# A change to a kernel

A Trainium2 kernel in Tile. Each change is traced through the code before it is run; then its result is given, and at the end why.

## The inputs

From the reference program:

~~~python
D_MODEL = 1024
BATCH = 1
SEQ = 256
DEPTH = 1
SSM_GROUP = 16
SSM_STATE = 64
SSM_WIDTH = D_MODEL // 2
SSM_GROUPS = SSM_WIDTH // SSM_GROUP
HEAD_DIM = 64
N_HEADS = D_MODEL // HEAD_DIM
N_KV = N_HEADS // 4
HPG = N_HEADS // N_KV
ATTN_WIDTH = N_HEADS * HEAD_DIM
KV_WIDTH = N_KV * HEAD_DIM
CMP_BLOCK = 32
CMP_STRIDE = 16
CMP_HIDDEN = 4 * HEAD_DIM
SLC_BLOCK = 64
SLC_TOPK = 16
WINDOW = 512
Q_CHUNK = 64
FORCED_SCORE = 1e4
IN_WIDTH = ATTN_WIDTH + 6 * KV_WIDTH + 3 * N_HEADS + SSM_WIDTH + 2 * D_MODEL
N_GROUPS = 4
EXP_PER_GROUP = 8
N_EXPERTS = N_GROUPS * EXP_PER_GROUP
TOPK_IN_GROUP = 2
D_EXPERT = D_MODEL // 4
MOE_BLOCK = 128
EPS = 1e-6
NEG = -1e30
GRID_W = 64
CTX_LEN = 256
NA_HEADS = 8
NA_WIN_R = 8
NA_WIN_C = 16
GQA_HEADS = 8
GQA_KV_HEADS = 2
Q_BLOCK = 128
ROPE_THETA = 10000.0
N_EXPERTS_2 = 32
TOP_K = 4
D_FF = D_MODEL
SWIGLU_LIMIT = 7.0
SWIGLU_ALPHA = 1.702
EXPERT_BLOCK = 128
NORM_EPS = 1e-6
NA_WIDTH = NA_HEADS * HEAD_DIM
IN_COLS = sum(IN_SPLITS)
def setup_inputs(seed=0):
    out = dict(first_inputs(seed))
    for name, value in second_inputs(seed + 1).items():
        if name != "x":
            out[name + "_2"] = value
    return out
def setup_inputs(seed=0):
    import zlib
    import numpy as np
    out = dict(_drawn_inputs(seed))
    spreads = {}
    factors = {'ada_b': 2.86,
     'norm1_g': 8.0,
     'ssm_lam_re': 8.0,
     'ssm_lam_im': 3.211,
     'ssm_log_dt': 3.302,
     'ssm_b_re': 4.525,
     'ssm_b_im': 6.224,
     'ssm_c_re': 5.281,
     'ssm_c_im': 4.282,
     'nsa_cmp_pos': 8.0,
     'norm2_g': 2.701,
     'moe_b_group': 8.0,
     'moe_b_expert': 7.041,
     'g_pre_mix_2': 2.766,
     'g_post_ffn_2': 4.008,
     'rpb_2': 4.691,
     'g_qnorm_2': 4.212,
     'g_knorm_2': 6.384,
     'b_router_2': 3.074,
     'b_gu_2': 8.0,
     'b_dn_2': 8.0}
    for name, (base, spread) in spreads.items():
        noise = np.random.default_rng([zlib.crc32(name.encode()), seed]).standard_normal(out[name].shape)
        drawn = base * np.exp(spread * noise) if base else spread * noise
        out[name] = __import__('jax').numpy.asarray(drawn.astype(out[name].dtype))
    for name, factor in factors.items():
        out[name] = (out[name] * factor).astype(out[name].dtype)
    return out
~~~

## The kernel

This version passes the check below. Parts that the changes do not touch are left out, as marked.

~~~python
import math
from collections import deque
from contextlib import ExitStack
import numpy as np
import concourse.bass as bass
import concourse.bacc as bacc
import concourse.tile as tile
from concourse import mybir
from concourse.bass import ds
from concourse.bass_utils import run_bass_kernel_spmd
F32 = mybir.dt.float32
I32 = mybir.dt.int32
# ... lines 13 to 15 left out
AX = mybir.AxisListType
PSUM = bass.MemoryType.PSUM
P = 128
D = 1024
# ... lines 20 to 70 left out
        self.tiles = {}
# ... lines 72 to 75 left out
    def add(self, pool, n, until=None):
# ... lines 77 to 105 left out
def _body(tc, nc, a, off, es, stop, dump):
    V, S, G, PE = nc.vector, nc.scalar, nc.gpsimd, nc.tensor
    cst = es.enter_context(tc.tile_pool(name="cst", bufs=1, reuse_waits="tile"))
    psum = es.enter_context(tc.tile_pool(name="psum", bufs=1, space=PSUM))
    sm = es.enter_context(tc.tile_pool(name="sm", bufs=4, reuse_waits="tile"))
    def ps(tag, bufs, name=None):
# ... lines 112 to 214 left out
    ring = Ring(nc.sync, pieces)
    ringp = es.enter_context(tc.tile_pool(name="ring", bufs=5, reuse_waits="tile"))
    x1 = cst.tile([P, 2, D], F32, name="x1")
# ... lines 218 to 225 left out
    pp = stp.enter_context(tc.tile_pool(name="pp", bufs=1, side="right", reuse_waits="tile"))
# ... lines 227 to 237 left out
    cx = pp.tile([P, 2, D], F32, name="cx")
# ... lines 239 to 297 left out
        pt = mmps()
# ... lines 299 to 315 left out
        S.activation(th, src, AF.Tanh, scale=0.5)
        h = sm.tile([P, 8], F32, name="hx")
        V.tensor_scalar(h, src, 0.5, None, op0=ALU.mult)
# ... lines 319 to 329 left out
    def mod_rows(key, lhs, pool=None):
        w = ring.get(key).rearrange("p (c f) -> p c f", c=8)
        pt = mmps()
# ... lines 333 to 337 left out
        S.copy(rows, pt)
        return rows
    def pick(pt, h, rows, sel=None):
# ... lines 341 to 350 left out
        pt = trps()
# ... lines 352 to 368 left out
    def expand(cols, dst, space=mmps):
        dv = dst.rearrange("q (p c) -> q c p", c=8)
        for h in range(2):
            pt = space()
            for c in range(4):
                PE.matmul(pt[:, P * c:P * c + P], bcast(cols[:, 4 * h + c:4 * h + c + 1], [P, P]), ident, start=True, stop=True)
            S.copy(dv[:, 4 * h:4 * h + 4], pt.rearrange("q (c p) -> q c p", c=4))
# ... lines 376 to 387 left out
    def rstd_from(ss, dst):
        V.tensor_tensor(ss[:, 0:1], ss[:, 0:1], ss[:, 1:2], op=ALU.add)
        V.tensor_scalar(ss[:, 0:1], ss[:, 0:1], 1.0 / D, 1e-6, op0=ALU.mult, op1=ALU.add)
        G.tensor_tensor(dst, ss[:, 0:1], mhalf, op=ALU.pow)
    def transposed(xn, dst, scale=None, shift=None):
        xv = xn.rearrange("t n (p c) -> t n c p", c=8)
        for cp in range(4):
# ... lines 395 to 398 left out
            if scale is None:
                S.copy(dst[:, 2 * cp:2 * cp + 2, :], pt.rearrange("p (c t) -> p c t", c=2))
# ... lines 401 to 411 left out
    def exact_exp(dst, src, shape, tag):
        def tl(nm, dt=F32):
            return pp.tile(shape, dt, name=f"{tag}_{nm}")
        y, kk, f, q, ki = tl("y"), tl("k"), tl("f"), tl("q"), tl("ki", I32)
# ... lines 416 to 425 left out
        V.tensor_tensor(q, q, f, op=ALU.mult)
        V.tensor_scalar(kk, kk, 127.0, None, op0=ALU.add)
        V.tensor_copy(ki, kk)
        V.tensor_scalar(ki, ki, 23, None, op0=ALU.logical_shift_left)
        V.scalar_tensor_tensor(dst, q, 1.0, ki.bitcast(F32), op0=ALU.add, op1=ALU.mult)
    def sincos(sin_dst, cos_dst, turns, tmp):
        V.tensor_scalar(tmp, turns, MAGIC, -MAGIC, op0=ALU.add, op1=ALU.add)
        V.tensor_tensor(turns, turns, tmp, op=ALU.subtract)
        tp = float(np.float32(2 * math.pi) * np.float32(1 - 2.0 ** -23))
        S.activation(sin_dst, turns, AF.Sin, scale=tp)
        V.scalar_tensor_tensor(tmp, turns, -1.0, turns, op0=ALU.mult, op1=ALU.max)
        S.activation(cos_dst, tmp, AF.Sin, scale=-tp, bias=halfpi[:tmp.shape[0]])
# ... lines 438 to 476 left out
    def scan_weights():
# ... lines 478 to 490 left out
        for j in range(2):
# ... lines 492 to 494 left out
            S.copy(BT[:, :, j, :], pt.rearrange("p (b q) -> p b q", b=4))
# ... lines 496 to 510 left out
    pt = trps()
# ... lines 512 to 514 left out
    g2 = mod_rows(("ada", 1, 0), cs, pp)
# ... lines 516 to 519 left out
    pick(pt1, 0, g2)
# ... lines 521 to 526 left out
    def proj_T(w, c0, pt, o=0, x=None, n=8):
# ... lines 528 to 530 left out
    def proj(w, c0, ncol, pt, n_t, x=None):
# ... lines 532 to 540 left out
    for b in range(4):
# ... lines 542 to 544 left out
        if b % 2 == 1:
            S.copy(uT[:, b - 1:b + 1, :], pt.rearrange("p (b t) -> p b t", b=2))
# ... lines 547 to 561 left out
        V.tensor_scalar(sq, sq, 0.044715, 1.0, op0=ALU.mult, op1=ALU.add)
        V.tensor_tensor(sq, sq, src, op=ALU.mult)
        S.activation(sq, sq, AF.Tanh, scale=math.sqrt(2.0 / math.pi))
        V.tensor_scalar(sq, sq, 0.5, 0.5, op0=ALU.mult, op1=ALU.add)
        V.tensor_tensor(dst, sq, src, op=ALU.mult)
    def scan_block(b):
        py = ps("o", 1)
# ... lines 569 to 597 left out
    def project_kv(br):
        w = wv("kv%d" % (br + 1))
        pt = mmps()
# ... lines 601 to 603 left out
        for s in range(2):
            (S.copy if s else V.tensor_copy)(kz[64 * s:64 * s + 64, br].rearrange("p (g s) t -> p s g t", g=2)[:, s],
                                             pv[64 * s:64 * s + 64])
        pt = mmps()
# ... lines 608 to 610 left out
        S.copy(vt[:, :, br, :], pt.rearrange("p (n f) -> p n f", n=2))
        ring.done()
    def project_q(gp):
        w = wv(("q", gp))
        for i2 in range(2):
# ... lines 616 to 622 left out
            S.copy(qT[:, 4 * gp + 2 * i2:4 * gp + 2 * i2 + 2, :], pt.rearrange("p (b t) -> p b t", b=2))
# ... lines 624 to 633 left out
    pt = trps()
# ... lines 635 to 646 left out
    msc = psn.tile([P, D], F32, tag="st0", name="msc")
    w = wv("kv0")
    for kv in range(2):
        pt = mmps()
# ... lines 651 to 653 left out
        for gp in range(2):
            for s in range(2):
                for r in range(2):
                    (S.copy if r else V.tensor_copy)(kx[64 * r:64 * r + 64, kv, 2 * gp + s, :], pv[64 * s:64 * s + 64, gp, r, :])
# ... lines 658 to 677 left out
    pt = trps()
# ... lines 679 to 681 left out
    S.copy(hT2[:, :, :P], pt[:, :T].rearrange("p (c q) -> p c q", c=2))
    pt = trps()
# ... lines 684 to 691 left out
    pt = trps()
# ... lines 693 to 701 left out
    pt = mmps()
# ... lines 703 to 706 left out
    V.tensor_scalar(gts, gts, 0.5, 0.5, op0=ALU.mult, op1=ALU.add)
# ... lines 708 to 719 left out
    for n in range(2):
        pt = ps("sc", 2)
# ... lines 722 to 729 left out
        V.tensor_reduce(mx, pn, axis=AX.X, op=ALU.max)
# ... lines 731 to 733 left out
        V.tensor_reduce(su, pn, axis=AX.X, op=ALU.add)
# ... lines 735 to 739 left out
    for g2 in range(2):
        pt = trps()
        for gg in range(2):
            for n in range(2):
                PE.transpose(pt[:, 256 * gg + 128 * n:256 * gg + 128 * n + 128],
                             pcm[:, n, 4 * (2 * g2 + gg):4 * (2 * g2 + gg) + 4, :].rearrange("p h n -> p (h n)"), ident)
        S.copy(pcT[:, 2 * g2:2 * g2 + 2, :], pt.rearrange("p (g t) -> p g t", g=2))
    attnT = pm.tile([P, 8, T], F32, name="attnT")
    for blk in range(8):
        gp, i = divmod(blk, 4)
        po = ps("o", 1)
        for s in range(2):
# ... lines 752 to 754 left out
            for br in range(2):
# ... lines 756 to 775 left out
                S.copy(eT, pt2[:, :384])
# ... lines 777 to 809 left out
        pt = mmps()
# ... lines 811 to 814 left out
        V.tensor_scalar(th, th, 0.5, 0.5, op0=ALU.mult, op1=ALU.add)
# ... lines 816 to 820 left out
        pt = mmps()
# ... lines 822 to 826 left out
    g1b = sta.enter_context(tc.tile_pool(name="pg1", bufs=1, reuse_waits="tile")).tile([P, D], F32, name="g1b")
# ... lines 828 to 852 left out
    nx1 = cst.tile([1, 8], I32, name="nx1")
    big1 = cst.tile([1, 1], I32, name="big1")
    def rs(shape, name, dt=F32):
        return pr.tile(shape, dt, name=name)
    def token_columns(n, xr):
        xv = x1[:, n].rearrange("t (p c) -> t c p", c=8)
        for h in range(2):
# ... lines 860 to 862 left out
            (S.copy if h else V.tensor_copy)(xr[:, 4 * h:4 * h + 4, :], pt.rearrange("p (c t) -> p c t", c=4))
    def logits(xr, wA):
        F = wA.shape[2]
        pt = mmps()
# ... lines 867 to 872 left out
        pt = trps()
# ... lines 874 to 889 left out
        pt = mmps()
# ... lines 891 to 949 left out
    def extra_blocks1():
        V.tensor_copy(cnt1, pcnt1)
        V.tensor_reduce(qm, cnt1[0:1, :].rearrange("p (q e) -> p q e", e=4), axis=AX.X, op=ALU.max)
        V.tensor_scalar(qm, qm, 1.0, -1.0, op0=ALU.max, op1=ALU.add)
        V.tensor_copy(nx1, qm)
        V.tensor_scalar(nx1, nx1, 5, None, op0=ALU.arith_shift_right)
        V.tensor_reduce(big1, nx1, axis=AX.X, op=ALU.max)
# ... lines 957 to 964 left out
    acc = p1.tile([P, 2, D], F32, name="acc")
    g2b = p1.tile([P, D], F32, name="g2b")
    pw1 = w1s.enter_context(tc.tile_pool(name="pw1", bufs=1, reuse_waits="tile"))
# ... lines 968 to 978 left out
    def gather1(q, slots, tag, sT=None, between=None):
# ... lines 980 to 1005 left out
        pt = trps()
# ... lines 1007 to 1010 left out
        S.copy(sT, pt[:, :T].rearrange("p (c s) -> p c s", c=2))
# ... lines 1012 to 1027 left out
    def turn1(act, aT):
        pt = trps()
# ... lines 1030 to 1032 left out
        S.copy(aT, pt[:, :T].rearrange("p (c s) -> p c s", c=2))
    def down1(q, aT, sT, first, tag, each=None):
        pds = []
        for h in range(2):
            pd = mmps() if not tag else trps() if h else xps()
            pds.append(pd)
            for c in range(2):
                for j in range(4):
                    w = ring.get(("dn1", 4 * q + j // 2 * 2)).rearrange("p (j c f) -> p j c f", j=2, c=2)
                    PE.matmul(pd[32 * j:32 * j + 32, :], aT[:, c, 32 * j:32 * j + 32], w[:, j % 2, c, 512 * h:512 * h + 512],
# ... lines 1043 to 1067 left out
    def head_norm(pv, nh, grow, dst, pool, tag, scale=1.0):
# ... lines 1069 to 1071 left out
        V.tensor_reduce(ss, sq, axis=AX.X, op=ALU.add)
# ... lines 1073 to 1077 left out
    def ctx0():
        w = wv(("ctx", 0))
        for b2 in range(2):
# ... lines 1081 to 1083 left out
            S.copy(kac[:, 2 * b2:2 * b2 + 2, :], pt.rearrange("p (b t) -> p b t", b=2))
        ring.done()
    def ctx1():
        w = wv(("ctx", 1))
        for n in range(2):
            pt = mmps()
            proj(w, 0, 512, pt, n, x=hcT)
            S.copy(vac[:, n], pt)
        ring.done()
    def ctx2():
        w = ring.get(("ctx", 2))[:, :2048].rearrange("p (c f) -> p c f", c=8)
        for n in range(2):
            pt = mmps()
            proj(w, 0, 256, pt, n, x=hcT)
            S.copy(vbc[:, n], pt[:, P:T])
# ... lines 1099 to 1102 left out
            S.copy(kbc[:, P * n:P * n + P], pt[:, :P])
        ring.done()
    def beyond1():
        more = nc.values_load(big1, min_val=0, max_val=7, skip_runtime_bounds_check_because="at most 256 tokens")
        with tc.If(more > 1):
            with tc.tile_pool(name="pf1", bufs=1, side="right", reuse_waits="tile") as pf:
# ... lines 1109 to 1111 left out
                for n in range(2):
                    hTf = pw1.tile([P, 8, P], F32, tag="xTx", name="hTf")
                    all_tokens(pf.tile([P, 2 * D], F32, tag="wg", name="xnf")[:, :D], rstd2, A2, sh2[:, :, 0], n, hTf)
                    with tc.For_i(0, 32, 1) as e:
                        for f in range(2):
                            wg = pf.tile([P, 8, 2, P], F32, tag="wg", name="wg")
                            wd = pf.tile([P, D], F32, tag="wd", name="wd")
# ... lines 1119 to 1130 left out
                            S.copy(avT, pt[:, :P])
                            for h in range(2):
                                pd = mmps()
                                PE.matmul(pd, avT, wd[:, 512 * h:512 * h + 512], start=True, stop=True)
                                o = acc[:, n, 512 * h:512 * h + 512]
                                gd = pf.tile([P, 512], F32, tag="fgd", name="fgd")
                                V.tensor_tensor(gd, pd, g2b[:, 512 * h:512 * h + 512], op=ALU.mult)
# ... lines 1138 to 1147 left out
    for q in range(8):
        if q == 2:
# ... lines 1150 to 1152 left out
            pcx = cxo.enter_context(tc.tile_pool(name="pcx", bufs=1, side="right", reuse_waits="tile"))
            kac = pcx.tile([P, 4, T], F32, tag="kac", name="kac")
            vac = pcx.tile([P, 2, 512], F32, tag="vac", name="vac")
            kvbc = pcx.tile([P, 2, T], F32, tag="kvbc", name="kvbc")
# ... lines 1157 to 1162 left out
        if q == 5:
            fgb = phc.tile([P, 2, D], F32, tag="hc", name="fgb")[:, 0]
# ... lines 1165 to 1167 left out
        sTx = pw1.tile([P, 2, P], F32, tag="sTx", name="sTx")
        nv = nc.values_load(nx1[0:1, q:q + 1], min_val=0, max_val=7, skip_runtime_bounds_check_because="at most 256 tokens")
        def extras():
            with tc.If(nv > 0):
                turn1(act1(up1(q, gather1(q, iota[:, 32:64], "x", sTx)[0], "x"), "x"), aTx)
        if q > 0:
            extras()
        act = act1(up1(q, xT, "", True) if q else pg[0], "")
        if q == 0:
            extras()
# ... lines 1178 to 1180 left out
        aT = pw1.tile([P, 2, P], F32, tag="aT", name="aT")
        turn1(act, aT)
        if q < 7:
            down1(q, aT, sT, q == 0, "")
        with tc.If(nv > 0):
            down1(q, aTx, sTx, False, "x")
        if q == 7:
            down1(q, aT, sT, False, "", finish_half)
# ... lines 1189 to 1196 left out
    for n in range(2):
        V.tensor_tensor(ssq[:, n, 0:1], ssq[:, n, 0:1], ssq[:, n, 1:2], op=ALU.add)
        V.tensor_scalar(rr[:, n, 0:1], ssq[:, n, 0:1], 1.0 / D, 1e-6, op0=ALU.mult, op1=ALU.add)
        V.tensor_scalar(rr[:, n, 1:2], ssq[:, n, 2:3], ssq[:, n, 3:4], 1.0 / D, op0=ALU.add, op1=ALU.mult)
# ... lines 1201 to 1238 left out
    for b2 in range(2):
        pt = mmps()
        for b in range(2):
            proj_T(w, 128 * (2 * b2 + b), pt, 256 * b, x=hT)
        S.copy(kaT[:, 2 * b2:2 * b2 + 2, :], pt.rearrange("p (b t) -> p b t", b=2))
# ... lines 1244 to 1248 left out
        pt = mmps()
# ... lines 1250 to 1257 left out
    for n in range(2):
        pt = mmps()
        proj(w, 0, 512, pt, n, x=hT)
        S.copy(va[:, n], pt)
# ... lines 1262 to 1281 left out
    for n in range(2):
        pt = mmps()
        proj(w, 0, 256, pt, n, x=hT)
        S.copy(vb[:, n], pt[:, P:T])
# ... lines 1286 to 1294 left out
        pt = mmps()
        proj(w, 0, 512, pt, n, x=hT)
# ... lines 1297 to 1303 left out
    def heads_to_columns():
        for n in range(2):
            pt = trps()
            PE.transpose(pt[:, :P], krs[n].rearrange("p h d -> p (h d)"), ident)
            for s in range(2):
                S.copy(kbz[64 * s:64 * s + 64, s, P * n:P * n + P], pt[64 * s:64 * s + 64, :P])
        for n in range(2):
# ... lines 1311 to 1313 left out
            S.copy(qbT[:, :, P * n:P * n + P], pt.rearrange("p (i t) -> p i t", i=4))
# ... lines 1315 to 1317 left out
    def finish(e, su, n, vals, out, s):
        V.reciprocal(su, su)
        V.tensor_scalar(e, e, su, None, op0=ALU.mult)
# ... lines 1321 to 1324 left out
        S.copy(eT, pt2)
        for j in range(4):
            PE.matmul(out, vals[j], eT[:, P * j:P * j + P], start=(j == 0), stop=(j == 3), tile_position=(0, 64 * s))
    def att_a(b):
        po = ps("o", 1)
        for s in range(2):
            h = 2 * b + s
            for n in range(2):
# ... lines 1333 to 1341 left out
                V.tensor_reduce(mx[:, 1:2], pt[:, T:], axis=AX.X, op=ALU.max)
# ... lines 1343 to 1348 left out
                vals = [(va if j < 2 else vac)[:, j % 2, 64 * h:64 * h + 64] for j in range(4)]
                finish(e, su[:, 0:1], n, vals, po[64 * s:64 * s + 64, P * n:P * n + P], s)
        V.tensor_copy(oaT[:, b, :].rearrange("p (n t) -> p n t", n=2), backwards(po[:, :T].rearrange("p (n t) -> p n t", n=2)))
    def att_b(b):
        po = ps("o", 1)
        for s in range(2):
            h = 2 * b + s
            g, i = divmod(h, 4)
            for n in range(2):
# ... lines 1358 to 1363 left out
                V.tensor_reduce(mx[:, 0:1], pt, axis=AX.X, op=ALU.max)
# ... lines 1365 to 1382 left out
    gtb = pk.tile([P, D], F32, name="gtb")
# ... lines 1384 to 1414 left out
    y = pk.tile([P, 2, D], F32, name="y2")
# ... lines 1416 to 1421 left out
    xrs = [pcx.tile([P, 8, P], F32, tag=("kac", "vac")[n], name="xr2") for n in range(2)]
    w = wv(("wo2", 0))
    w_ = wv(("wo2", 1))
    def mixed2(n, j, between=None):
        pt = mmps()
        for c in range(8):
            PE.matmul(pt, sg[:, c, 128 * n:128 * n + 128], (w, w_)[j][:, c, :], start=(c == 0), stop=(c == 7))
            if c == 4 and between is not None:
                between()
        V.tensor_tensor(y[:, n, 512 * j:512 * j + 512], pt, gtb[:, 512 * j:512 * j + 512], op=ALU.mult)
        S.activation(ps("o", 1), pt, AF.Square, accum_out=ssy[:, n, j:j + 1])
    def added2(n):
        rstd_from(ssy[:, n], ry[:, n:n + 1])
        for h in range(2):
            o = slice(512 * h, 512 * h + 512)
            V.scalar_tensor_tensor(x1[:, n, o], y[:, n, o], ry[:, n:n + 1], x1[:, n, o], op0=ALU.mult, op1=ALU.add)
            square_half(ss4, n, h)
    mixed2(0, 0)
    mixed2(1, 0)
    ring.done()
    mixed2(0, 1)
    added2(0)
    mixed2(1, 1, lambda: token_columns(0, xrs[0]))
    ring.done()
    lt = logits(xrs[0], wA2)
    rstd_from(ss4[:, 0], r4[:, 0:1])
    added2(1)
    token_columns(1, xrs[1])
    rstd_from(ss4[:, 1], r4[:, 1:2])
    b2s.close()
    if stop == "x3":
        nc.sync.dma_start(dump["x1"], x1)
        return
    ringx = es.enter_context(tc.tile_pool(name="ringx", bufs=NR3, reuse_waits="tile"))
    ring.add(ringx, NR3)
    p2 = es.enter_context(tc.tile_pool(name="p2", bufs=1, reuse_waits="tile"))
    acc = phc.tile([P, 2, D], F32, tag="hc", name="acc2")
    W2 = p2.tile([P, 2, 32], F32, name="W2")
    posm2 = p2.tile([P, 2, 32], F32, name="posm2")
    cnt2 = p2.tile([P, 32], F32, name="cnt2")
    nx2 = p2.tile([1, 32], I32, name="nx2")
    bgu = pcx.tile([P, 512], F32, tag="kvbc", name="bgu")
    bdn = p2.tile([64, 512], F32, name="bdn")
    G.dma_start(bgu, a["b_gu_2"][0].rearrange("e (q f) -> (e q) f", q=4))
    G.dma_start(bdn, a["b_dn_2"][0].rearrange("e (q f) -> (e q) f", q=2))
    r2 = es.enter_context(ExitStack())
    pr = r2.enter_context(tc.tile_pool(name="pr2", bufs=1, side="right", reuse_waits="tile"))
    lg2 = pr.tile([P, 2, 32], F32, name="lg2")
    M2 = pr.tile([P, 2, 32], F32, name="M2")
    t8s = []
    ohs = sm.tile([P, 512], F32, tag="modrows", bufs=1, name="oh4")[:, :256].rearrange("p (n k e) -> p n k e", n=2, k=4)
    for n in range(2):
        t8 = pr.tile([P, 8], F32, tag="u8", bufs=2, name="u8")
        i8 = pr.tile([P, 8], U32, tag="j8", bufs=2, name="j8")
        f8 = pr.tile([P, 8], F32, tag="f8", bufs=2, name="f8_")
        oh = ohs[:, n]
        if n:
            lt = logits(xrs[1], wA2)
        V.scalar_tensor_tensor(lg2[:, n], lt, r4[:, n:n + 1], cb2, op0=ALU.mult, op1=ALU.add)
        V.max(t8, lg2[:, n])
        V.max_index(i8, t8, lg2[:, n])
        V.tensor_copy(f8, i8)
        V.tensor_tensor(oh, bcast(iota[:, None, 0:32], [P, 4, 32]), bcast(f8[:, 0:4, None], [P, 4, 32]), op=ALU.is_equal)
        V.tensor_reduce(M2[:, n], oh.rearrange("p k e -> p e k"), axis=AX.X, op=ALU.add)
        t8s.append(t8)
    pcnt2 = slots_of(M2, posm2)
    def weights2():
        for n in range(2):
            t8, oh = t8s[n], ohs[:, n]
            sc = pr.tile([P, 8], F32, tag="sc8", bufs=2, name="sc8")
            V.tensor_scalar(sc[:, 5:6], t8[:, 0:1], -1.0, None, op0=ALU.mult)
            S.activation(sc[:, 0:4], t8[:, 0:4], AF.Exp, bias=sc[:, 5:6], accum_out=sc[:, 4:5])
            V.reciprocal(sc[:, 4:5], sc[:, 4:5])
            V.tensor_scalar(sc[:, 0:4], sc[:, 0:4], sc[:, 4:5], None, op0=ALU.mult)
            V.tensor_tensor(oh, oh, bcast(sc[:, 0:4, None], [P, 4, 32]), op=ALU.mult)
            V.tensor_reduce(W2[:, n], oh.rearrange("p k e -> p e k"), axis=AX.X, op=ALU.add)
    def extra_blocks2():
        V.tensor_copy(cnt2, pcnt2)
        qm2 = pr.tile([1, 32], F32, name="qm2")
        V.tensor_scalar(qm2, cnt2[0:1, :], 1.0, -1.0, op0=ALU.max, op1=ALU.add)
# ... lines 1502 to 1508 stand in the diff
        for nm, t in (("W2", W2), ("cnt2", cnt2), ("nx2", nx2)):
            nc.sync.dma_start(dump[nm], t)
        return
    w2s = es.enter_context(ExitStack())
    pw2 = w2s.enter_context(tc.tile_pool(name="pw2", bufs=1, reuse_waits="tile"))
    xv = x1.rearrange("t n (p c) -> t n c p", c=8)
    G.memset(acc, 0.0)
    def gather2(e, ne, slots, tag, sT=None, between=None):
        m = slots.shape[1]
        w = m * ne
        Sm = pw2.tile([P, 2, ne, m], F32, tag="Sm2" + tag, name="Sm2")
        Sw = pw2.tile([P, 2, ne, m], F32, tag="Sw2" + tag, name="Sw2")
        es_ = slice(e, e + ne)
        for n in range(2):
            V.tensor_tensor(Sw[:, n], bcast(posm2[:, n, es_, None], [P, ne, m]), bcast(slots[:, None, :], [P, ne, m]), op=ALU.is_equal)
            V.tensor_scalar(Sm[:, n], Sw[:, n], r4[:, n:n + 1], None, op0=ALU.mult)
            if between is None:
                V.tensor_tensor(Sw[:, n], Sw[:, n], bcast(W2[:, n, es_, None], [P, ne, m]), op=ALU.mult)
        xT = pw2.tile([P, 8, w], F32, tag="xT2" + tag, name="xT2")
        per = min(8, 512 // w)
        for c0 in range(0, 8, per):
            pt = xps() if tag else ps("sc", 2)
            for c in range(per):
                for n in range(2):
                    PE.matmul(pt[:, w * c:w * c + w], xv[:, n, c0 + c, :], Sm[:, n].rearrange("p e s -> p (e s)"), start=(n == 0), stop=(n == 1))
            for c in range(per):
                cc = c0 + c
                if c0:
                    S.activation(xT[:, cc], pt[:, w * c:w * c + w], AF.Identity, scale=A4[:, cc:cc + 1], bias=sh4[:, cc])
                else:
                    V.tensor_scalar(xT[:, cc], pt[:, w * c:w * c + w], A4[:, cc:cc + 1], sh4[:, cc], op0=ALU.mult, op1=ALU.add)
        if between is not None:
            between(xT)
            for n in range(2):
                V.tensor_tensor(Sw[:, n], Sw[:, n], bcast(W2[:, n, es_, None], [P, ne, m]), op=ALU.mult)
        pt = trps()
        for n in range(2):
            PE.transpose(pt[:w, P * n:P * n + P], Sw[:, n].rearrange("p e s -> p (e s)"), ident)
        if sT is None:
            sT = pw2.tile([w, 2, P], F32, tag="sT2", bufs=2, name="sT2")
        S.copy(sT, pt[:w, :T].rearrange("p (n t) -> p n t", n=2))
        return xT, sT
    def up2(e, xT):
        pg = [mmps(), mmps()]
        first = -1 if e else 0
        for c in list(range(first, 8)) + [-1] * (e == 0):
            w = None if c < 0 else ring.get(("gu", e, c // 2)).rearrange("p (c f) -> p c f", c=2)[:, c % 2]
            for i in range(2):
                for j in range(2):
                    r, o = 4 * e + 2 * i + j, 1024 * i + 512 * j
                    PE.matmul(pg[i][64 * j:64 * j + 64, :], bcast(ident[:, r:r + 1], [P, 64]) if c < 0 else xT[:, c, :],
                              bgu if c < 0 else w[:, o:o + 512], start=(c == first), stop=(c == (7 if e else -1)), tile_position=(0, 64 * j))
            if e and c % 2 and c > 0:
                ring.done()
        return pg
    def act2(pg, l=None):
        n = pg[0].shape[1]
        g = pw2.tile([P, 512], F32, tag="g2", name="g2")[:, :n]
        V.tensor_scalar(g, pg[0], 7.0, None, op0=ALU.min)
        sgm = pw2.tile([P, 512], F32, tag="s2", name="s2")[:, :n]
        S.activation(sgm, g, AF.Sigmoid, scale=1.702)
        if l is None:
            l = pw2.tile([P, 512], F32, tag="l2", name="l2")
        V.tensor_scalar(l, pg[1], 7.0, -7.0, op0=ALU.min, op1=ALU.max)
        V.scalar_tensor_tensor(l, l, 1.0, g, op0=ALU.add, op1=ALU.mult)
        V.tensor_tensor(l, l, sgm, op=ALU.mult)
        return l
    def turn2(pool, tag, l):
        pt = trps()
        for i in range(4):
            PE.transpose(pt[:, P * i:P * i + P], l[:, P * i:P * i + P], ident)
        aT = pool.tile([P, 4, 2, 64], F32, tag=tag, name="aT2")
        S.copy(aT, pt.rearrange("p (i j s) -> p i j s", i=4, j=2))
        return aT
    def bias2(e):
        pd = mmps()
        for j in range(2):
            r = 2 * e + j
            PE.matmul(pd[64 * j:64 * j + 64, :], bcast(ident[:64, r:r + 1], [64, 64]), bdn, start=True, stop=False, tile_position=(0, 64 * j))
        return pd
    def down2(e, pd, aT, y):
        for f in range(8):
            w = ring.get(("dn", e, f // 4)).rearrange("p (c f) -> p c f", c=4)[:, f % 4]
            for j in range(2):
                PE.matmul(pd[64 * j:64 * j + 64, :], aT[:, f % 4, f // 4, :], w[:, 512 * j:512 * j + 512], start=False, stop=(f == 7),
                          tile_position=(0, 64 * j))
            if f % 4 == 3:
                ring.done()
        for j in range(2):
            S.copy(y[:, 512 * j:512 * j + 512], pd[64 * j:64 * j + 64, :])
    def scatter2(y, sT):
        for n in range(2):
            for h in range(2):
                pc = ps("sc", 2)
                PE.matmul(pc, sT[:, n, :], y[:, 512 * h:512 * h + 512], start=True, stop=True)
                o = acc[:, n, 512 * h:512 * h + 512]
                V.tensor_tensor(o, o, pc, op=ALU.add)
    def extra_up(e, b, l, sT):
        xT, _ = gather2(e, 1, iota[:, 32 * b:32 * b + 32], "x", sT)
        pt = mmps()
        for c in range(8):
            w = ring.get(("gu", e, c // 2)).rearrange("p (c i f) -> p c i f", c=2, i=2)[:, c % 2]
            for j in range(4):
                PE.matmul(pt[32 * j:32 * j + 32].rearrange("p (i f) -> p i f", i=2), xT[:, c, :], w[:, :, 256 * j:256 * j + 256],
                          start=(c == 0), stop=False, tile_position=(0, 32 * j))
        for j in range(4):
            for i in range(2):
                r = 4 * e + 2 * i + j // 2
                PE.matmul(pt[32 * j:32 * j + 32, 256 * i:256 * i + 256], bcast(ident[:, r:r + 1], [P, 32]),
                          bgu[:, 256 * (j % 2):256 * (j % 2) + 256], start=False, stop=(i == 1), tile_position=(0, 32 * j))
        pg = [pt[:, 256 * i:256 * i + 256] for i in range(2)]
        act2(pg, l)
    def extra_down(e, l, sT):
        pt = trps()
        for i in range(2):
            PE.transpose(pt[:, P * i:P * i + P], l[:, P * i:P * i + P], ident)
        aT = pw2.tile([P, 2, 4, 32], F32, tag="xT2x", name="aTx2")
        S.copy(aT, pt[:, :T].rearrange("p (i j s) -> p i j s", i=2, j=4))
        pd = xps()
        for f in range(-1, 8):
            w = None if f < 0 else ring.get(("dn", e, f // 4)).rearrange("p (c f) -> p c f", c=4)[:, f % 4]
            for q in range(4):
                out = pd[32 * q:32 * q + 32, 0:256]
                if f < 0:
                    r = 2 * e + q // 2
                    PE.matmul(out, bcast(ident[:64, r:r + 1], [64, 32]), bdn[:, 256 * (q % 2):256 * (q % 2) + 256],
                              start=True, stop=False, tile_position=(0, 32 * q))
                else:
                    PE.matmul(out, aT[:, f % 2, f // 2, :], w[:, 256 * q:256 * q + 256], start=False, stop=(f == 7),
                              tile_position=(0, 32 * q))
        y = pcx.tile([P, D], F32, tag="vac", name="yx2")[:32]
        for q in range(4):
            (S.copy if q % 2 else V.tensor_copy)(y[:, 256 * q:256 * q + 256], pd[32 * q:32 * q + 32, 0:256])
        scatter2(y, sT)
    first64 = iota[:, 0:64]
    def beyond2():
        more = nc.values_load(big2, min_val=0, max_val=7, skip_runtime_bounds_check_because="at most 256 tokens")
        with tc.If(more > 3):
            big, small = ring.spare("big"), ring.spare("small")
            hTf = big[:, :8 * T].rearrange("p (c t) -> p c t", c=8)
            wgf = big[:, 8 * T:]
            wg = wgf.rearrange("p (c j f) -> p c j f", c=8, j=2)
            cuts = np.cumsum([0, D, D, T, P, P, P, P, 64, 64])
            wd, bd_, bg, g, sgm, l, lT, wov, wtm = [small[:, i:j] for i, j in zip(cuts[:-1], cuts[1:])]
            wov, wtm = [t.rearrange("p (n e) -> p n e", n=2) for t in (wov, wtm)]
            bd_, bg = bd_[0:1], bg[0:1]
            for n in range(2):
                all_tokens(wgf[:, :D], r4, A4, sh4[:, :, 0], n, hTf[:, :, P * n:P * n + P])
            V.scalar_tensor_tensor(wov, posm2, 128.0, W2, op0=ALU.is_ge, op1=ALU.mult)
            with tc.For_i(0, 32, 1) as e:
                nc.sync.dma_start(bd_, a["b_dn_2"][0][ds(e, 1), :])
                def add_out(lhs, rhs, n, h):
                    pd = mmps()
                    PE.matmul(pd, lhs, rhs, start=True, stop=True)
                    o = acc[:, n, 512 * h:512 * h + 512]
                    V.scalar_tensor_tensor(o, pd, wov[:, n, 0:1], o, op0=ALU.mult, op1=ALU.add)
                for n in range(2):
                    for h in range(2):
                        add_out(k("ones")[0:1, :], bd_[:, 512 * h:512 * h + 512], n, h)
                for f in range(8):
                    for j in range(2):
                        o = D * j + P * f
                        nc.sync.dma_start(wg[:, :, j], wgu[ds(e, 1), :, o:o + P].rearrange("o (p c) f -> p (o c) f", p=P))
                        nc.sync.dma_start(bg[:, P * j:P * j + P], a["b_gu_2"][0][ds(e, 1), o:o + P])
                    nc.sync.dma_start(wd, wdn[ds(e, 1), P * f:P * f + P, :].rearrange("o p f -> (o p) f"))
                    for n in range(2):
                        pg = mmps()
                        PE.matmul(pg[:, :T], k("ones")[0:1, :], bg, start=True, stop=False)
                        for c in range(8):
                            PE.matmul(pg[:, :T], hTf[:, c, P * n:P * n + P], wg[:, c].rearrange("p j f -> p (j f)"), start=False, stop=(c == 7))
                        V.tensor_scalar(g, pg[:, :P], 7.0, None, op0=ALU.min)
                        S.activation(sgm, g, AF.Sigmoid, scale=1.702)
                        V.tensor_scalar(l, pg[:, P:T], 7.0, -7.0, op0=ALU.min, op1=ALU.max)
                        V.scalar_tensor_tensor(l, l, 1.0, g, op0=ALU.add, op1=ALU.mult)
                        V.tensor_tensor(l, l, sgm, op=ALU.mult)
                        pt = trps()
                        PE.transpose(pt[:, :P], l, ident)
                        S.copy(lT, pt[:, :P])
                        for h in range(2):
                            add_out(lT, wd[:, 512 * h:512 * h + 512], n, h)
                V.tensor_copy(wtm[:, :, 0:31], wov[:, :, 1:32])
                V.tensor_copy(wov[:, :, 0:31], wtm[:, :, 0:31])
    pg = []
    def first2(xT):
        pg.extend(up2(0, xT[:, :, 0:64]))
        weights2()
        extra_blocks2()
    cur = gather2(0, 2, first64, "", between=first2)
    ordered.close()
    r2.close()
    old = None
    def overflow(e):
        sTx = [pw2.tile([32, 2, P], F32, tag=f"sTx{b}", name="sTx2") for b in range(2)]
        lx = [pw2.tile([P, 256], F32, tag=f"lx{b}", name="lx2") for b in range(2)]
        nv = nc.values_load(nx2[0:1, e:e + 1], min_val=0, max_val=7, skip_runtime_bounds_check_because="at most 256 tokens")
        def extras():
            with tc.If(nv > 1):
                extra_up(e, 2, lx[0], sTx[0])
                with tc.If(nv > 2):
                    extra_up(e, 3, lx[1], sTx[1])
        def rest():
            with tc.If(nv > 1):
                extra_down(e, lx[0], sTx[0])
                with tc.If(nv > 2):
                    extra_down(e, lx[1], sTx[1])
        return extras, rest
    for e in range(30):
        odd = e % 2
        xT, sT = cur
        if not odd:
            y = pcx.tile([P, D], F32, tag="kac", name="yy2")
        extras, rest = overflow(e)
        if e:
            extras()
        l = act2(up2(e, xT[:, :, 64 * odd:64 * odd + 64]) if e else pg)
        if e == 0:
            extras()
            ring.done(4)
        if odd:
            cur = gather2(e + 1, 2, first64, "")
        if old is not None:
            scatter2(*old)
            old = None
        rest()
        pd = bias2(e)
        down2(e, pd, turn2(pw2, "g2", l), y[64 * odd:64 * odd + 64])
        if odd:
            old = (y, sT)
    xT, sT = cur
    y = pcx.tile([P, D], F32, tag="kac", name="yy2")
    extras, rest = overflow(30)
    extras()
    l = act2(up2(30, xT[:, :, 0:64]))
    scatter2(*old)
    aT = turn2(pcx, "vac", l)
    fin2 = ring.spare("fin2")
# ... lines 1745 to 1756 stand in the diff
            pc = ps("sc", 2) if n == 0 else trps() if h else xps()
# ... lines 1758 to 1764 stand in the diff
        o = slice(512 * h, 512 * h + 512)
        PE.matmul(pc, sT[:, n, :], y[:, o], start=False, stop=True)
        S.activation(fin2[:, 3 * D:3 * D + 512], pc, AF.Square, accum_out=ssa[:, n, h:h + 1])
        V.tensor_tensor(z2[:, n, o], pc, gt2b[:, o], op=ALU.mult)
        if h:
            rstd_from(ssa[:, n], ra[:, n:n + 1])
    for n in range(2):
        for h in range(2):
            o = slice(512 * h, 512 * h + 512)
            V.scalar_tensor_tensor(acc[:, n, o], z2[:, n, o], ra[:, n:n + 1], x1[:, n, o], op0=ALU.mult, op1=ALU.add)
            (nc.scalar if h else nc.sync).dma_start(a["out"][0, P * n:P * n + P, o], acc[:, n, o])
_INS = [
    "x", "c", "ada_w", "ada_b", "norm1_g", "w_in", "ssm_lam_re", "ssm_lam_im", "ssm_log_dt", "ssm_b_re", "ssm_b_im",
    "ssm_c_re", "ssm_c_im", "ssm_d", "ssm_w_glu", "ssm_w_o", "nsa_cmp_pos", "nsa_cmp_w1", "nsa_cmp_w2", "nsa_w_o",
    "w_out", "norm2_g", "moe_w_group", "moe_b_group", "moe_w_expert", "moe_b_expert", "moe_w_gate", "moe_w_up",
    "moe_w_down", "final_g", "c_2", "ctx_2", "c_ctx_2", "w_mod_2", "b_mod_2", "g_pre_mix_2", "g_post_mix_2",
    "g_pre_ffn_2", "g_post_ffn_2", "w_in_2", "rpb_2", "g_qnorm_2", "g_knorm_2", "w_out_a_2", "w_out_b_2", "w_o_2",
    "w_router_2", "b_router_2", "w_gu_2", "b_gu_2", "w_dn_2", "b_dn_2",
]
def kernel(**inputs):
    nc = bacc.Bacc("TRN2", target_bir_lowering=False, num_devices=1)
    consts, off = shape_constants()
    arrays = {f"in_{n}": np.ascontiguousarray(inputs[n]) for n in _INS}
    arrays["in_consts"] = consts
    aps = {n[3:]: nc.dram_tensor(n, v.shape, mybir.dt.from_np(v.dtype), kind="ExternalInput").ap() for n, v in arrays.items()}
    aps["out"] = nc.dram_tensor("out", (1, T, D), F32, kind="ExternalOutput").ap()
    with tile.TileContext(nc) as tc:
        body(tc, aps, off)
    r = run_bass_kernel_spmd(nc, [arrays], core_ids=[0])
    return r.results[0]["out"]
~~~

## The check

Each version is built for the chip and then run in the instruction-level simulator with its race detector on. The run must end, and the outputs must be finite and agree with the reference within bounds. A version can fail by a data race, a semaphore race, a deadlock, NaN or inf, wrong values, a read of memory that it has not written, or a refusal by the build. The simulator fills memory that was never written with NaN and refuses most reads of bytes that still belong to an earlier tile. Tile gives a tile its slot at its first write; tiles of one tag take their slots in the order in which the code first writes them, while other ready work may be reordered; a deadlock over slots is found when the kernel is built.

## Change 1, to the kernel above

~~~diff
--- before.py
+++ after.py
@@ -1502,7 +1502,10 @@
         V.tensor_copy(nx2, qm2)
         V.tensor_scalar(nx2, nx2, 5, None, op0=ALU.arith_shift_right)
         V.tensor_reduce(big2, nx2, axis=AX.X, op=ALU.max)
+        V.tensor_reduce(last2, nx2[:, 30:32], axis=AX.X, op=ALU.max)
+        V.scalar_tensor_tensor(last2, big2, -2, last2, op0=ALU.add, op1=ALU.max)
     big2 = p2.tile([1, 1], I32, name="big2")
+    last2 = p2.tile([1, 1], I32, name="last2")
     if stop == "r2":
         weights2()
         extra_blocks2()
@@ -1745,12 +1748,16 @@
     gt2b, z2 = fin2[:, :D], fin2[:, D:3 * D].rearrange("p (n d) -> p n d", n=2)
     expand(gc[:, 3, :, 0], gt2b, trps)
     l = act2(up2(31, xT[:, :, 64:128]))
-    down2(30, bias2(30), aT, y[0:64])
-    rest()
-    extras, rest = overflow(31)
-    extras()
-    rest()
-    beyond2()
+    pd = bias2(30)
+    aT31 = turn2(pw2, "g2", l)
+    down2(30, pd, aT, y[0:64])
+    rare = nc.values_load(last2, min_val=0, max_val=7, skip_runtime_bounds_check_because="at most 256 tokens")
+    with tc.If(rare > 1):
+        rest()
+        extras, rest = overflow(31)
+        extras()
+        rest()
+        beyond2()
     sums = []
     for n in range(2):
         for h in range(2):
@@ -1758,7 +1765,7 @@
             PE.matmul(pc, ident, acc[:, n, 512 * h:512 * h + 512], start=True, stop=False)
             sums.append((n, h, pc))
     pd = bias2(31)
-    down2(31, pd, turn2(pw2, "g2", l), y[64:128])
+    down2(31, pd, aT31, y[64:128])
     ssa = pw2.tile([P, 2, 2], F32, name="ssa")
     ra = pw2.tile([P, 2], F32, name="ra")
     for n, h, pc in sums:
~~~

### Trace

1. Inventory of the diff, in order.
 - Hunk 1a: two VectorE instructions at the end of `extra_blocks2` write `last2` from `nx2[:, 30:32]` and `big2`.
 - Hunk 1b: `last2` is a new `[1, 1]` I32 tile in `p2`, 4 bytes per partition before padding.
 - Hunk 2a: `bias2(30)` (an `mmps` PSUM tile) is issued before the call to `down2`. `aT31 = turn2(pw2, "g2", l)` is new here, using `trps` and pool `pw2`, tag `"g2"`.
 - Hunk 2b: `rare` is loaded from `last2`. `rest()` for 30, both overflow parts for 31, and `beyond2()` go under `tc.If(rare > 1)`.
 - Hunk 3: `down2(31, ...)` takes `aT31` instead of calling `turn2` itself.

2. Is the guard value right? `nx2` holds (max(count, 1) - 1) >> 5, at most 7 for 256 tokens. `V.tensor_reduce(last2, nx2[:, 30:32], axis=AX.X, op=ALU.max)` gives the larger of the last two. `V.scalar_tensor_tensor(last2, big2, -2, last2, op0=ALU.add, op1=ALU.max)` gives max(big2 - 2, that).
 - `rare > 1` therefore holds when `nx2[30]` or `nx2[31]` exceeds 1, or when `big2` exceeds 3. These are exactly the inner tests `nv > 1` and `more > 3`.
 - The second operand is at least 0, so the result lies in 0..7, within `min_val=0, max_val=7`. Integers this small are exact in VectorE's fp32 arithmetic.

3. Are the new names bound and written before use? `last2` is assigned in `_body` after `extra_blocks2` is defined and before `first2` calls it. The reduction writes `last2` before the second instruction reads it in place. `big2` is written one line earlier. Tile tracks all these edges, and both operands start at partition 0. Nothing opens here.

4. Skipping the block on ordinary inputs: `lx` and `sTx` of overflow 30 are filled only under `nv > 1`, which implies `rare > 1`. Hence the reads in `rest()` keep their producer. Values are unaffected by the guard.

5. Does the ring still hold the weights? In the new order `up2(31)` calls `ring.done()` before `extra_up(31)` gets `("gu", 31, ...)`. `down2(30)` likewise finishes before `extra_down(30)`. Both orders match the removed lines: `up2(31)`, then `down2(30)`, `rest()`, `extras()`. `Ring`'s body is left out; the sequence of its calls here does not change.

6. The moved transpose: which slot does `aT31` take, and until when? `turn2` allocates `aT = pool.tile([P, 4, 2, 64], F32, tag=tag, name="aT2")` with `pool = pw2` and `tag = "g2"`. The pool is `tc.tile_pool(name="pw2", bufs=1, ...)`, and the call gives no `bufs`, so `"g2"` has one slot of 2048 bytes.
 - The other user of the tag is in `act2`: `g = pw2.tile([P, 512], F32, tag="g2", name="g2")[:, :n]`.
 - `aT31` is first written by `S.copy(aT, pt.rearrange(...))` in hunk 2a. The `g` of `act2(up2(31, ...))` has had all its readers by then, so `aT31` can obtain the slot.
 - Its last readers are the matmuls in `down2(31, pd, aT31, y[64:128])`, after the `If`.

7. Does anything between those two points need tag `"g2"`? Inside the `If`, `extras()` of `overflow(31)` traces `extra_up(31, 2, lx[0], sTx[0])`. That ends in `act2(pg, l)`, whose first write is `V.tensor_scalar(g, pg[0], 7.0, None, op0=ALU.min)` into a new `"g2"` tile. A second one follows for `extra_up(31, 3, ...)`.
 - The body of `tc.If` is traced and scheduled whatever the run-time value of `rare`, so a small count does not remove this allocation.
 - With one slot, the new `g` cannot be placed until `aT31` is released, and a release depends on all accessors of the tile, the `down2(31)` matmuls included.

8. Could the scheduler place `down2(31)` before the `If`, so the slot comes free? `down2(31)` accumulates into `pd = bias2(31)`, a tile from `mmps()`. `extra_up(31)` also takes `pt = mmps()` earlier in the code.
 - Tiles of a tag are first written in code order, so `bias2(31)`'s first write follows `extra_up(31)`'s `pt`, which is inside the `If`.
 - An `If` is scheduled as one unit, with no outside instruction interleaved. `down2(31)` must therefore follow the whole block, which contains the `g` write that waits for `down2(31)`.
 - Cycle: `g` in `extra_up(31)` waits for the release of `aT31`; the release waits for `down2(31)`; that waits for `bias2(31)`, behind the block holding `g`. `mmps` itself is in the omitted lines.

9. Did the earlier arrangement meet this? Previously `turn2(pw2, "g2", l)` was called in the argument of `down2(31, ...)`, after `extras()`, so both extra `g` tiles had ended before `aT` was first written. In the loop, too, `extras()` precedes `act2(up2(e, ...))` and `turn2` comes after it. For expert 30 the transposed tile uses `turn2(pcx, "vac", l)`, keeping it off `"g2"` while `act2(up2(31, ...))` allocates there. The new line drops that separation for expert 31.

10. Other tags under the `If`: is `"vac"` caught likewise? `aT` for 30 is in `pcx` tag `"vac"` and is last read by `down2(30)`, before the `If`. `extra_down`'s `y` in `"vac"` comes later and finds it free. `l` of `up2(31)` in tag `"l2"` is read by the early `turn2`; the extras pass their own `lx`, so `"l2"` is not requested.

11. PSUM in hunk 2a: `pd = bias2(30)` stays open across `turn2`, which takes a `trps` tile. `up2(31)`'s two `mmps` tiles have had their readers in `act2` before that. No extra bank is named by the new order.

12. Weighing: the guard arithmetic, the names and the values hold. The single `"g2"` slot is held by `aT31` across a block whose own `act2` calls need it, on every input and schedule, because slots are assigned at build time. No other fault is met earlier. The forecast is that the build finds a slot deadlock.

Verdict before the run: it deadlocks (chance of passing: 4 in 100).

### Result

The version deadlocked.

~~~text
DeadlockException: Deadlock detected!
Tile big_20610 (needed by I-20176, BassTileConditionalBlock from kernel.py::1755) is waiting for a slot of tag 'w' of pool 'ring' (bufs=5); all of that tag's slots are held by fin2_20082, w291_19602, w296_20024, w297_20034, w298_20044.
If the tiles on a line above must be live at the same time, raise bufs= for their tag or give some of them another tag.
  line 1798, in kernel: with tile.TileContext(nc) as tc:
~~~

## Trying a fix

The message says `big_20610`, requested by `beyond2()`, cannot get a 'w' slot of 'ring' for the block at line 1755, `with tc.If(rare > 1):`. Its five slots hold `fin2_20082`, read to the end, and `w291_19602`, `w296_20024`, `w297_20034` and `w298_20044`, likely pieces of `dn` 30, `gu` 31 and `dn` 31. The new `If` put their readers `rest()` and `extras()` into one unit with `big`, so their releases follow that unit. The same wrap likely traps `lx0` and `sTx0` of expert 30 against those of 31. `beyond2()` must stand outside, behind its own `If`, and the two experts need separate guarded blocks. Independently, steps 7 and 8 hold: `aT31` must leave "g2". "xT2" suits it, since `up2(31)` is the last reader of `xT`.

~~~diff
--- before.py
+++ after.py
@@ -1750,13 +1750,14 @@
     l = act2(up2(31, xT[:, :, 64:128]))
     pd = bias2(30)
-    aT31 = turn2(pw2, "g2", l)
+    aT31 = turn2(pw2, "xT2", l)
     down2(30, pd, aT, y[0:64])
     rare = nc.values_load(last2, min_val=0, max_val=7, skip_runtime_bounds_check_because="at most 256 tokens")
     with tc.If(rare > 1):
         rest()
+    with tc.If(rare > 1):
         extras, rest = overflow(31)
         extras()
         rest()
-        beyond2()
+    beyond2()
     sums = []
     for n in range(2):
~~~

Expert 30's `rest()` block now ends before expert 31's begins, and both end before `beyond2()` asks for `big`, so the weight slots, `lx0` and `sTx0` can be released in between. `aT31` needs 2048 bytes of the 4096-byte "xT2" slot, which no later printed line requests. No space is added. What remains open is `values_load` inside an `If`, the deeper nesting, and the left-out bodies of `Ring` and `all_tokens`. Passing is likely. Chance of passing: 82 in 100.

The patched version passed the check.

The pass confirms that the separated blocks build and that the outputs agree with the reference; whether these inputs enter the guarded blocks is not printed, and the version was not run on a chip. The patch cures the fault and keeps the guard over experts 30 and 31. It gives up the single block, and `beyond2()` under the guard, so the `big2` term in `last2` is no longer needed. No run tested the "xT2" move or the split between the experts alone, so "need separate guarded blocks" is unproven. The weight pieces were guessed, with `Ring` left out. If the guess is right, the patch does not free all of them before `beyond2()`, as the try had it: `down2(31)` reads the `dn` 31 pieces after `beyond2()` in the code, and only the pieces of `dn` 30 and `gu` 31 have their last readers in the guarded blocks.

## Why change 1 failed

Tile schedules an `If` as one unit, and a tile from outside that the unit reads is not released until the unit ends. A tile first written inside therefore cannot take that slot; this follows from the message and the unit scheduling. Before change 1 each part had its own `If`, so the weights last read by the earlier ones could be released before `beyond2` took its spares.

On a chip. The build stops while the instructions are being ordered, so no program exists and nothing reaches a chip.

The trace in hindsight. The outcome was foreseen, but by another cause: the trace argued a cycle over tag `"g2"`, while the message names tag `w` of pool `ring`. The `"g2"` cycle looks real too, but was not run alone; the patched version does not have it.

Step 12 is false: "No other fault is met earlier"; the reported wait is `big` on `w`. Step 9 is false in "In the loop, too, `extras()` precedes `act2(up2(e, ...))`": at e = 0 it follows. Step 10 surveyed other tags but omitted `w`, `sTx` and `lx`. Step 5 compared the order of ring calls, with `Ring` left out, and did not ask when the slots are released. Step 8 leaned on the omitted `mmps`. Steps 6 and 7 hold: 4*2*64*4 = 2048 bytes, one slot.

To carry over. When several conditional blocks are merged into one, list every pooled tile first written inside the merged block, ring spares included. Check that its tag has a slot for it that is not held by a tile from outside that the same block, or code that must follow the block, still reads.
